# A change to a kernel

A Trainium2 kernel in raw Bass. Each change is traced through the code before it is run; then its result is given, and at the end why.

## The inputs

From the reference program:

~~~python
D_MODEL = 2048
BATCH = 1
SEQ = 256
DEPTH = 2
N_MIXERS = 2
N_RET_LAYERS = (DEPTH + 1) // 2
N_POOL_LAYERS = DEPTH // 2
EPS = 1e-6
N_RET_HEADS = 8
RET_QK_DIM = D_MODEL
RET_V_DIM = 2 * D_MODEL
RET_HEAD_QK = RET_QK_DIM // N_RET_HEADS
RET_HEAD_V = RET_V_DIM // N_RET_HEADS
RET_GATE_DIM = RET_V_DIM
RET_IN_COLS = 2 * RET_QK_DIM + RET_V_DIM + RET_GATE_DIM
RET_CHUNK = 128
ROPE_BASE = 10000.0
POOL_WIDTH = 2 * D_MODEL
POOL_WINDOWS = (2, 4, 8, 16)
POOL_GROUPS = len(POOL_WINDOWS)
POOL_GROUP_DIM = POOL_WIDTH // POOL_GROUPS
DEPTH_2 = 1
Q_BLOCK = 128
ROPE_THETA = 10000.0
NORM_EPS = 1e-6
MLA_HEADS = 8
MLA_NOPE_DIM = 128
MLA_ROPE_DIM = 64
MLA_V_DIM = 128
MLA_Q_LORA = 512
MLA_KV_LORA = 256
MLA_OUT = MLA_HEADS * MLA_V_DIM
DIFF_HEADS = 4
DIFF_HEAD_DIM = 128
DIFF_V_DIM = 2 * DIFF_HEAD_DIM
DIFF_W = DIFF_HEADS * 2 * DIFF_HEAD_DIM
DIFF_OUT = DIFF_HEADS * DIFF_V_DIM
MIX_WIDTH = MLA_OUT + DIFF_OUT
IN_WIDTH = sum(IN_SPLITS)
MEM_TOKENS = 256
X_HEADS = 4
def setup_inputs(seed=0):
    out = dict(first_inputs(seed))
    for name, value in second_inputs(seed + 1).items():
        if name != "x":
            out[name + "_2"] = value
    return out
def setup_inputs(seed=0):
    import zlib
    import numpy as np
    out = dict(_drawn_inputs(seed))
    spreads = {}
    factors = {'pool_b_grp': 5.028,
     'g_mix_2': 3.021,
     'g_q_lat_2': 8.0,
     'g_kv_lat_2': 8.0,
     'lambda_k1_2': 8.0,
     'g_diff_sub_2': 4.928,
     'g_xattn_2': 8.0,
     'g_mem_2': 8.0,
     'g_ffn_2': 4.295,
     'g_final_2': 2.738}
    for name, (base, spread) in spreads.items():
        noise = np.random.default_rng([zlib.crc32(name.encode()), seed]).standard_normal(out[name].shape)
        drawn = base * np.exp(spread * noise) if base else spread * noise
        out[name] = __import__('jax').numpy.asarray(drawn.astype(out[name].dtype))
    for name, factor in factors.items():
        out[name] = (out[name] * factor).astype(out[name].dtype)
    return out
~~~

## The kernel

This version passes the check below. Parts that the changes do not touch are left out, as marked.

~~~python
import math
from contextlib import ExitStack
import concourse.bass as bass
from concourse import mybir
import numpy as np
F32 = mybir.dt.float32
F32R = mybir.dt.float32r
I32 = mybir.dt.int32
ACT = mybir.ActivationFunctionType
ALU = mybir.AluOpType
AXX = mybir.AxisListType.X
P = 128
SEQ = 256
TT = SEQ // P
D = 2048
KT = D // P
NB = 512
UK = 4
RAW = 4
HS = 4
LS = 4
BK = 32
PAD = 16
EPS = 1e-6
# ... lines 25 to 29 left out
FC = FFN // NB
# ... lines 31 to 45 left out
class Pos:
    def __init__(self, at, i=None, step=0):
        self.at, self.i, self.step = at, i, step
    def __add__(self, n):
        return Pos(self.at + n, self.i, self.step)
    def __sub__(self, n):
        return Pos(self.at - n, self.i, self.step)
    def __mod__(self, m):
        assert self.step % m == 0
        return self.at % m
    def __floordiv__(self, m):
        assert self.step % m == 0
        return Pos(self.at // m, self.i, self.step // m)
    def value(self, times=1, plus=0):
        v = self.at * times + plus
        return v if self.i is None else self.i * (self.step * times) + v
class Steps:
    def __init__(self, eng, sem):
        self.eng, self.sem, self.pos = eng, sem, Pos(0)
    def mark(self, ins):
        ins.then_inc(self.sem, 1)
        self.pos = self.pos + 1
    def wait(self):
        self.eng.wait_ge(self.sem, self.pos.value())
# ... lines 70 to 76 left out
def build(nc, x, ret_w_in, ret_w_out, pool_w_in, pool_w_grp, pool_b_grp, pool_w_out, final_norm, mem, positions,
          w_in, w_uq, w_ukv, lambda_q1, lambda_k1, lambda_q2, lambda_k2, w_out, w_xq, w_xk, w_xv, w_xo,
          w_gate, w_up, w_down, g_final, x_turned, mem_turned, gains_a, gains_b,
          identity, ret_cos, ret_sin, decay, counts, inv_freq, out):
    with ExitStack() as ctx:
        def sb(name, shape, dt=F32):
            return ctx.enter_context(nc.sbuf_tensor(name, shape, dt))
        def sem(name):
            return ctx.enter_context(nc.semaphore(name))
        def stage(*tensors):
            with ExitStack() as st:
                made = [st.enter_context(nc.sbuf_tensor(t[0], t[1], t[2] if len(t) > 2 else F32)) for t in tensors]
            return made
        raw = sb("raw", [P, RAW, 2, 2, NB])
        hi = sb("hi", [P, HS, 2, NB], F32R)
        lo = sb("lo", [P, LS, 2, NB], F32R)
        X = sb("X", [P, TT, D])
# ... lines 94 to 99 stand in the diff
        al = sb("al", [P, 8, SEQ], F32R)
        mh, ml = stage(("mh", [P, 8, SEQ], F32R), ("ml", [P, 8, SEQ], F32R))
        lamb, invb, ang, turns, arg = stage(
            ("lamb", [P, 4, P]), ("invb", [P, 96]),
            ("ang", [P, TT, 96]), ("turns", [P, 2, TT, 96]), ("arg", [P, 2, TT, 96]))
        sb("mix_place", [P, 2 * 8 * SEQ])
        ident = sb("ident", [P, P])
        gain1 = sb("gain1", [P, P])
        gain2 = sb("gain2", [P, P])
        gain_in = sb("gain_in", [P, KT])
# ... lines 110 to 113 left out
        stat = sb("stat", [P, 128])
        junk = sb("junk", [P, NB])
# ... lines 116 to 118 left out
        SQ = stat[:, 0:8].rearrange("p (t c) -> p t c", t=TT)
        SS = stat[:, 8:10]
        MS = stat[:, 10:12]
        RS = stat[:, 12:14]
        RSK = stat[:, 14:16]
        R1 = stat[:, 16:18]
        R2 = stat[:, 18:20]
        RM = stat[:, 20:22]
        RQ = stat[:, 22:24]
        RKV = stat[:, 24:26]
        BN = stat[:, 26:38].rearrange("p (t s) -> p t s", t=TT)
        MV = stat[:, 38:46].rearrange("p (h t s) -> p h t s", h=2, t=TT)
        VR = stat[:, 46:50]
        GS = stat[:, 50:54]
        DS = stat[:, 54:62]
# ... lines 134 to 143 left out
        TOP = stat[:, 112:114]
# ... lines 145 to 174 left out
        mp, qn, mtmp, kn, mpT = stage(
            ("mp", [P, 2, TT, SEQ]), ("qn", [P, 2, TT, 384]), ("mtmp", [P, 2, TT * 2 * MLA_ROPE]),
            ("kn", [P, TT, 2, P]), ("mpT", [P, TT, SEQ]))
        xqn, xqT, xkn, xkT, memn, xv, memT = stage(
            ("xqn", [P, TT, NB]), ("xqT", [P, X_HEADS, SEQ]), ("xkn", [P, TT, NB]), ("xkT", [P, X_HEADS, SEQ]),
            ("memn", [P, TT, D]), ("xv", [P, TT, X_HEADS * X_D]), ("memT", [P, KT, SEQ]))
        xp, xpT = (memT[:, 8 * n:8 * (n + 1), :].rearrange("p (h t) s -> p h t s", h=X_HEADS) for n in range(2))
# ... lines 182 to 185 left out
        sg, fg, gfb, fblk, fT = stage(("sg", [P, TT, NB]), ("fg", [P, TT, NB]), ("gfb", [P, D]),
                                      ("fblk", [P, TT, 4, 4 * BK]), ("fT", [P, TT * 4, 4 * BK]))
        across = [nc.dram_tensor(f"across{n}", (TT * P, 4, 4 * BK), F32).ap() for n in range(2)]
        def bank(name):
            return ctx.enter_context(nc.psum_tensor(name, [P, NB], F32))
        pair = [[bank(f"job{p}{t}") for t in range(TT)] for p in range(2)]
        gbank = [bank(f"group{n}") for n in range(2)]
        abank = [bank(f"att{n}") for n in range(2)]
        raw_landed = [sem(f"raw_landed{n}") for n in range(RAW)]
        hi_ready, lo_ready, half_used = sem("hi_ready"), sem("lo_ready"), sem("half_used")
        drained = [sem("drained0"), sem("drained1")]
        group_filled, group_hi, group_done = sem("group_filled"), sem("group_hi"), sem("group_done")
        att_filled, att_read = sem("att_filled"), sem("att_read")
        ident_in = sem("ident_in")
        u_landed, m_mixed, m_high, m_low = sem("u_landed"), sem("m_mixed"), sem("m_high"), sem("m_low")
        t_blocked, t_out, t_in, t_high, t_low = sem("t_blocked"), sem("t_out"), sem("t_in"), sem("t_high"), sem("t_low")
        xt_high, xt_low, rk_ready, dq_ready = sem("xt_high"), sem("xt_low"), sem("rk_ready"), sem("dq_ready")
        mem_in, x_in = ([sem(f"{n}_in{c}") for c in range(4)] for n in ("mem", "x"))
        xT_in, memT_in = [sem(f"xT_in{c}") for c in range(5)], sem("memT_in")
# ... lines 205 to 210 stand in the diff
        squares, inverse, rms_ready, rs_both = sem("squares"), sem("inverse"), sem("rms_ready"), sem("rs_both")
        gn_inverse, gn_ready, gates = sem("gn_inverse"), sem("gn_ready"), sem("gates")
        lam_sums, lam_exp = sem("lam_sums"), sem("lam_exp")
        rope_arg, rope_ready, roped, w_roped, m_roped = (
            sem("rope_arg"), sem("rope_ready"), sem("roped"), sem("w_roped"), sem("m_roped"))
        maxes, probs, o_scaled = sem("maxes"), sem("probs"), sem("o_scaled")
        x_renewed, out_ready, stored = sem("x_renewed"), [sem("out_ready0"), sem("out_ready1")], sem("stored")
# ... lines 218 to 250 left out
        FU, FJ, FG, FQ = OUT4_U + 4, OUT4_J + 4, OUT4_G + 8, OUT4_Q + 8
# ... lines 252 to 257 left out
        DOWN_U, DOWN_J = FU - 4 + 12 * FC, FJ - 4 + 6 * FC
        DOWN_G, DOWN_Q = FG, FQ
        SQUARES = [0] + [int(v) for v in np.cumsum([8, 8, 8, 8, 8, 2, 2, 8, 8, 8, 8])]
# ... lines 261 to 271 left out
                return (2 * units + 1, 3 * units + 1, 4 * units + 1, 4 * units + 2)[c]
            return (2 * units, 3 * units, 4 * units, 4 * units + 1)[c]
        def rows_of(tile):
            return tile.rearrange("p b (k c) -> p k b c", c=BK)
        def tokens_of(dst, k):
            return dst[:, k, :].rearrange("p (b c) -> p b c", c=BK)
        def mixed_of(i):
# ... lines 279 to 284 stand in the diff
        def _(sp):
            def load(U, src, k=UK, n=NB):
                if not (U.i is None and U.at < RAW):
                    sp.wait_ge(lo_ready, U.value(2, -2 * RAW + 2))
                dst = raw[:, U % RAW].rearrange("p a b n -> p (a b) n")
                if n > NB:
                    dst = raw[:, U % RAW].rearrange("p a b n -> p a (b n)")
                sp.dma_start(dst[:, 0:k, 0:n], src).then_inc(raw_landed[U % RAW], 16)
            def rows(w, k0, col, n=NB, k=UK):
                return w[bass.ds(k0, k * P), bass.ds(col, n)].rearrange("(k p) n -> p k n", p=P)
            w_ret, w_ro, w_pi, w_po = ret_w_in[0], ret_w_out[0], pool_w_in[0], pool_w_out[0]
            w_grp = pool_w_grp[0].rearrange("g k n -> (g k) n")
# ... lines 297 to 303 stand in the diff
            def small_tables(u):
                if u == 0:
                    for c in range(4):
                        sp.dma_start(*columns(X, x, c)).then_inc(x_in[c], 16)
                elif u == 1:
                    for n, table in enumerate((ret_cos, ret_sin)):
                        sp.dma_start(rcs[:, n], table.rearrange("(t p) c -> p t c", p=P)).then_inc(rcs_in, 16)
                    sp.dma_start(ident[:, :], identity).then_inc(ident_in, 16)
                    decay_of(0)
                elif u == 2:
                    sp.dma_start(gain2[:, 0:G_DF + 2], gains_b).then_inc(gains2_in, 16)
                else:
                    for n, v in enumerate((lambda_q1, lambda_k1, lambda_q2, lambda_k2)):
                        sp.dma_start(lamb[:, n, :], v.broadcast_to([P, P])).then_inc(tab_in, 16)
                    sp.dma_start(invb[:, :], inv_freq.broadcast_to([P, 96])).then_inc(tab_in, 16)
                    sp.dma_start(posi[:, :], positions[0].rearrange("(t p) -> p t", p=P)).then_inc(tab_in, 16)
            def ret_turn(i):
                U, _, A = ret_at(i)
                first, h = i == 0, i
                for c in range(2):
                    for u in range(4):
                        if first and c == 0 and u == 0:
                            half = raw[:, 0].rearrange("p a b n -> p (a b) n")
                            turned_x(0, 2, 4)
                            sp.dma_start(half[:, 0:2, :], rows(w_ret, 0, h * NB, k=2)).then_inc(raw_first, 16)
                            turned_x(2, 2, 0)
                            sp.dma_start(half[:, 2:4, :], rows(w_ret, 256, h * NB, k=2)).then_inc(raw_landed[0], 16)
                        else:
                            if first and c == 0:
                                turned_x(4 * u, 4, u)
                            load(U + (4 * c + u), rows(w_ret, 512 * u, h * NB + D * c))
                        if first and c == 1:
                            small_tables(u)
                    if c == 0 and not first:
                        sp.wait_ge(att_read, (A - 4).value())
# ... lines 339 to 354 left out
            def pool_turn(i):
                U, J, _, _ = pool_at(i)
                first, g = i == 0, i
                for c in range(2):
                    for j in range(2):
                        for u in range(4):
                            load(U + (8 * c + 4 * j + u), rows(w_pi, 512 * u, g * POOL_GW + (2 * D * c + NB * j)))
                    if c == 0:
                        wait_drained(sp, J - (5 if i > 1 else 1))
                        if first:
                            sp.dma_start(cnt[:, :, :], counts.broadcast_to([P, POOL_GROUPS, PAD])).then_inc(cnt_in, 16)
                        sp.dma_start(bb[:, :], pool_b_grp[0, bass.ds(g, 1), :].broadcast_to([P, POOL_GW])).then_inc(bb_in, 16)
# ... lines 367 to 377 left out
            sp.dma_start(fnb, final_norm.rearrange("(a n) -> a n", a=1).broadcast_to([P, D])).then_inc(fn_in, 16)
# ... lines 379 to 384 left out
                    load(Pos(WU + 4 * j + u), rows(w_in[0], 512 * u, col, n), n=n)
            for j in range(4):
                load(Pos(MU + j), rows(w_uq[0], 0, 384 * j, 384), n=384)
            for u in range(2):
                load(Pos(MU + 4 + u), rows(w_ukv[0], 0, 2 * NB * u, 2 * NB, k=2), k=2, n=2 * NB)
            for j in range(4):
# ... lines 391 to 397 stand in the diff
                load(Pos(OUT3_U + n), rows(w_out[0], 512 * u, NB * j))
            for n, w in enumerate((w_xq, w_xk, w_xv)):
                for u in range(4):
                    load(Pos(XU + 4 * n + u), rows(w[0], 512 * u, 0))
            for j in range(4):
                load(Pos(OUT4_U + j), rows(w_xo[0], 0, NB * j))
            def ffn_turn(i, n):
# ... lines 405 to 408 left out
                if n == 0:
                    sp.wait_ge(half_used, 2 * FU)
                    sp.dma_start(gfb[:, :], g_final.rearrange("(a n) -> a n", a=1).broadcast_to([P, D])).then_inc(gf_in, 16)
# ... lines 412 to 416 left out
                    for j in range(4):
                        load(U + j, rows(w_down[0], c * NB - NB, NB * j))
            ffn_turn(0, 0)
            ffn_turn(1, 1)
            with sp.Fori(2, FC) as i:
                ffn_turn(i, 2)
# ... lines 423 to 432 stand in the diff
        def _(pool):
            def turn_across(n, blk, turned):
                pool.wait_ge(t_blocked, n + 1)
                if n >= 2:
                    pool.wait_ge(t_in, 64 * (n - 1))
                pool.dma_start(across[n % 2].rearrange("(t p) q c -> p t (q c)", p=P),
                               blk.rearrange("p t q c -> p t (q c)")).then_inc(t_out, 16)
                pool.wait_ge(t_out, 16 * (n + 1))
                for q in range(4):
                    pool.dma_start(turned[BK * q:BK * (q + 1), :, :],
                                   across[n % 2][:, q, :].rearrange("(b i) c -> i b c", i=BK)).then_inc(t_in, 16)
# ... lines 444 to 461 left out
            for i in range(FC):
                turn_across(NF + i, fblk[:, :, :, :], fT[:, :, :])
        @block.scalar
        def _(act):
            counted = Steps(act, squares)
            def sum_of_squares(src, n, to):
                if counted.pos.at:
                    counted.wait()
                counted.mark(act.activation(junk[:, 0:n], src, ACT.Square, accum_out=to))
            def split_hi(U, n=NB, halves=(0, 1), across=False):
                if U.i is None and U.at == 0:
                    act.wait_ge(raw_first, 16)
                else:
                    act.wait_ge(raw_landed[U % RAW], (U // RAW).value(16, 16))
                for h in halves:
                    if U.i is None and U.at == 0 and h == 1:
                        act.wait_ge(raw_landed[0], 16)
                    if not (U.i is None and U.at * 2 + h < HS):
                        act.wait_ge(half_used, U.value(2, h - HS + 1))
                    src = raw[:, U % RAW, :, h, :] if across else raw[:, U % RAW, h, :, 0:n]
                    act.activation(hi[:, (U.at * 2 + h) % HS, :, 0:n], src, ACT.Copy).then_inc(hi_ready, 1)
            def group_split(G, dst, k, gain=None, col=0):
                act.wait_ge(group_filled, G.value(plus=1))
                b = gbank[G % 2]
                if gain is None:
                    act.activation(dst[:, k:k + 2, :], b[:, :].rearrange("p (k s) -> p k s", k=2),
                                   ACT.Copy).then_inc(group_hi, 1)
                else:
                    act.activation(dst[:, k, :], b[:, 0:SEQ], ACT.Copy, scale=gain[:, col:col + 1])
                    act.activation(dst[:, k + 1, :], b[:, SEQ:2 * SEQ], ACT.Copy,
                                   scale=gain[:, col + 1:col + 2]).then_inc(group_hi, 1)
            def turned_high(n, turned, dst, k0):
                act.wait_ge(t_in, 64 * (n + 1))
                for k in range(4):
                    ins = act.activation(tokens_of(dst, k0 + k), rows_of(turned)[:, k], ACT.Copy,
                                         scale=gain_cur[:, k0 + k:k0 + k + 1])
                ins.then_inc(t_high, 1)
            def x_across(m, c, gain, col):
                act.wait_ge(t_in, 64 * (NX[m] + c + 1))
                for k in range(4):
                    ins = act.activation(tokens_of(xh, 4 * c + k), rows_of(xL[m][c])[:, k], ACT.Copy,
# ... lines 503 to 505 left out
                square(X, c)
            def copy_across(n, dst, turned, ready):
                act.wait_ge(t_in, 64 * (n + 1))
                act.activation(dst.rearrange("p k (b c) -> p k b c", c=BK), rows_of(turned), ACT.Copy).then_inc(ready, 1)
            def drain(J, U_end, dst, scale, func=ACT.Copy, n=NB):
                wait_job(act, U_end)
                for t in range(TT):
                    ins = act.activation(dst(t), pair[J % 2][t][:, 0:n], func, scale=scale[:, t:t + 1])
                ins.then_inc(drained[J % 2], 1)
            def square(src, c):
                for t in range(TT):
                    sum_of_squares(src[:, t, NB * c:NB * (c + 1)], NB, SQ[:, t, c:c + 1])
            def root(dst, src, n):
                act.wait_ge(inverse, n)
                act.activation(dst, src, ACT.Sqrt).then_inc(rms_ready, 1)
# ... lines 521 to 541 left out
            act.dma_start(gain1[:, 0:G_FN + KT], gains_a).then_inc(gains1_in, 16)
# ... lines 543 to 552 left out
            def first_scales():
# ... lines 554 to 557 left out
                act.wait_ge(rms_ready, 1)
                act.activation(RSK, RS, ACT.Copy, scale=RET_DK ** -0.5).then_inc(rsk_ready, 1)
                act.wait_ge(rsk_ready, 1)
            def ret_turn(i):
                U, J, _ = ret_at(i)
                first, last = i == 0, i == RET_PAIRS - 1
                def gate_job(U_end, J):
                    drain(J, U_end, lambda t: rz[:, 1, t, :], RS, ACT.Silu)
# ... lines 566 to 574 left out
                for u in range(4):
# ... lines 576 to 578 left out
                    if u == 1:
                        if not first:
                            act.wait_ge(t_low, TR + 2 * i - 1)
                        drain(J, U, lambda t: rqn[:, t, :], RS)
# ... lines 583 to 592 left out
                for u in range(4):
                    split_hi(U + u)
                    if u == 1:
                        drain(J, U, lambda t: rv[:, 0, t, :], RS)
# ... lines 597 to 603 left out
                for u in range(4):
                    split_hi(U + u)
                    if u == 1:
                        drain(J, U, lambda t: rv[:, 1, t, :], RS)
# ... lines 608 to 611 left out
                for u in range(4):
                    split_hi(U + u)
                    if u == 1:
                        drain(J, U, lambda t: rz[:, 0, t, :], RS, ACT.Silu)
                U, J = U + 4, J + 1
                act.wait_ge(gn_inverse, i + 1)
                act.activation(GS, VR, ACT.Sqrt).then_inc(gn_ready, 1)
# ... lines 619 to 632 left out
            act.wait_ge(rms_ready, 2)
            def pad_group(i, c):
# ... lines 635 to 638 left out
                act.activation(upad[:, :, PAD:].rearrange("p k (b c) -> p k b c", c=BK), rows_of(unT[c]),
                               ACT.Copy).then_inc(u_landed, 1)
            def mixed_high(i, c):
                act.wait_ge(m_mixed, 2 * i + c + 1)
                act.activation(mh[:, 4 * c:4 * c + 4, :], mixed_of(i)[:, :, PAD:], ACT.Copy).then_inc(m_high, 1)
            def pool_turn(i):
# ... lines 645 to 651 left out
                for u in range(4):
                    split_hi(U + u)
                    if u == 1:
                        drain(J, U, lambda t: un[:, 0, t, :], RS)
# ... lines 656 to 658 left out
                for u in range(4):
                    split_hi(U + u)
                    if u == 1:
                        drain(J, U, lambda t: un[:, 1, t, :], RS)
                        pad_group(i, 0)
                U, J = U + 4, J + 1
                for u in range(4):
                    split_hi(U + u)
                    if u == 1:
                        drain(J, U, lambda t: pz[:, 0, t, :], RS, ACT.Silu)
# ... lines 669 to 671 left out
                for j in range(2):
# ... lines 673 to 676 left out
                    if j == 0:
                        drain(J, U, lambda t: pz[:, 1, t, :], RS, ACT.Silu)
# ... lines 679 to 693 left out
            for n in range(2):
                act.wait_ge(x_renewed, 2 * n + 2)
# ... lines 696 to 702 left out
            drain(Pos(WJ), Pos(WU + 4), lambda t: wn[:, 0, t, :], RS)
# ... lines 704 to 712 left out
            def diff_out(h):
# ... lines 714 to 717 left out
                act.activation(o, abank[A % 2][:, :].rearrange("p (t n) -> p t n", t=TT), ACT.Copy).then_inc(att_read, 1)
# ... lines 719 to 721 left out
            for j in range(2, 8):
                J = Pos(WJ + j - 1)
                for u in range(4):
                    split_hi(Pos(WU + 4 * j + u), n=CKV_N if j == 7 else NB)
                    if u == 1:
# ... lines 727 to 729 left out
                        if j <= 4:
                            drain(J, U, lambda t: wn[:, (j - 1) % 2, t, :], RS)
                        elif j <= 6:
                            drain(J, U, lambda t: dvn[:, t, NB * (j - 5):NB * (j - 4)], RS)
                        else:
                            drain(J, U, lambda t: cqn[:, t, :], RS)
# ... lines 736 to 752 left out
            def drain_keys(j):
                J = Pos(MJ + 4 + j)
                act.wait_ge(half_used, 2 * (MU + 4) + j + 1)
# ... lines 756 to 765 left out
            drain(Pos(WJ + 7), Pos(WU + 32), lambda t: ckn[:, t, :], RS, n=CKV_N)
# ... lines 767 to 770 left out
            act.wait_ge(rms_ready, 5)
# ... lines 772 to 804 left out
            act.wait_ge(memT_in, 16)
# ... lines 806 to 812 left out
            act.wait_ge(rms_ready, 8)
            drain(Pos(XJ), Pos(XKU), lambda t: xqn[:, t, :], RS)
# ... lines 815 to 825 left out
            act.wait_ge(rms_ready, 9)
# ... lines 827 to 838 left out
            root(RS, MS, 10)
            act.wait_ge(rms_ready, 10)
            def hidden_high(I, dst):
                act.wait_ge(t_in, (I + (NF - TF)).value(64))
                act.activation(dst[:, 0:4, :].rearrange("p k (b c) -> p k b c", c=BK),
                               rows_of(fT[:, :, :]), ACT.Copy).then_inc(t_high, 1)
            def ffn_turn(i, n):
# ... lines 846 to 852 left out
                for u in range(4):
                    split_hi(U + u)
                    if u == 1:
                        if n == 1:
                            wait_drained(act, J - 1)
                        drain(J, U, lambda t: sg[:, t, :], RS, ACT.Silu)
                U = U + 4
                if n:
                    for j in range(4):
                        split_hi(U + j)
            ffn_turn(0, 0)
# ... lines 864 to 881 stand in the diff
        def _(dve):
            steps = Steps(dve, dve_step)
            def then(ins):
                steps.mark(ins)
                steps.wait()
            def split_lo(U, n=NB, halves=(0, 1), across=False):
                for h in halves:
                    dve.wait_ge(hi_ready, U.value(2, h + 1))
                    if not (U.i is None and U.at * 2 + h < LS):
                        dve.wait_ge(half_used, U.value(2, h - LS + 1))
                    src = raw[:, U % RAW, :, h, :] if across else raw[:, U % RAW, h, :, 0:n]
                    dve.tensor_tensor(lo[:, (U.at * 2 + h) % LS, :, 0:n], src,
                                      hi[:, (U.at * 2 + h) % HS, :, 0:n].bitcast(F32), ALU.subtract).then_inc(lo_ready, 1)
            def group_low(G, Q, dst, high, k, gain=None, col=0):
                dve.wait_ge(group_hi, Q.value(plus=1))
                b = gbank[G % 2]
                if gain is None:
                    dve.tensor_tensor(dst[:, k:k + 2, :], b[:, :].rearrange("p (k s) -> p k s", k=2),
                                      high[:, k:k + 2, :].bitcast(F32), ALU.subtract).then_inc(group_done, 1)
                else:
                    for n in range(2):
                        ins = dve.scalar_tensor_tensor(
                            dst[:, k + n, :], b[:, SEQ * n:SEQ * (n + 1)], gain[:, col + n:col + n + 1],
                            high[:, k + n, :].bitcast(F32), ALU.mult, ALU.subtract)
                    ins.then_inc(group_done, 1)
            def group_copy(G, dst):
                dve.wait_ge(group_filled, G.value(plus=1))
                dve.tensor_copy(dst, gbank[G % 2][:, :].rearrange("p (k s) -> p k s", k=2)).then_inc(group_done, 1)
            def turned_low(n, turned, dst, high, k0):
                dve.wait_ge(t_high, n + 1)
                for k in range(4):
                    ins = dve.scalar_tensor_tensor(tokens_of(dst, k0 + k), rows_of(turned)[:, k],
                                                   gain_cur[:, k0 + k:k0 + k + 1],
                                                   tokens_of(high, k0 + k).bitcast(F32), ALU.mult, ALU.subtract)
                ins.then_inc(t_low, 1)
            def x_crossed(m, c, gain, col):
                for k in range(4):
                    if k % 2 == 0:
                        dve.wait_ge(xt_high, 6 * m + 2 * c + k // 2 + 1)
                    ins = dve.scalar_tensor_tensor(tokens_of(xl, 4 * c + k), rows_of(xL[m][c])[:, k],
                                                   gain[:, col + 4 * c + k:col + 4 * c + k + 1],
                                                   tokens_of(xh, 4 * c + k).bitcast(F32), ALU.mult, ALU.subtract)
# ... lines 924 to 932 left out
            def accumulate(J, U_end, c):
                wait_job(dve, U_end)
                for t in range(TT):
                    xs = X[:, t, NB * c:NB * (c + 1)]
                    ins = dve.tensor_tensor(xs, pair[J % 2][t][:, :], xs, ALU.add)
                ins.then_inc(drained[J % 2], 1)
            def invert(n, width=D, sums=4, eps=EPS):
                dve.wait_ge(squares, SQUARES[n])
                then(dve.tensor_reduce(SS, SQ[:, :, 0:sums], AXX, ALU.add))
                then(dve.tensor_scalar(TOP, SS, 1.0 / width, eps, ALU.mult, ALU.add))
                dve.reciprocal(MS, TOP).then_inc(inverse, 1)
# ... lines 944 to 975 left out
            dve.memset(junk[:, :], 0.0).then_inc(cleared, 1)
# ... lines 977 to 1034 left out
            def head_out(hd, A):
                b = [abank[(A + t) % 2] for t in range(TT)]
                for t in range(TT):
                    dve.wait_ge(att_filled, (A + t).value(plus=1))
# ... lines 1039 to 1046 left out
                for t in range(TT):
                    dve.tensor_scalar(rg[:, hd, t, :], b[t][:, :], MV[:, hd, t, 0:1], None, ALU.subtract).then_inc(att_read, 1)
            def ret_turn(i):
# ... lines 1050 to 1109 left out
                for hd in range(2):
                    dve.wait_ge(att_filled, (A + hd).value(plus=1))
                    b = abank[(A + hd) % 2]
                    dve.tensor_tensor(sT[:, hd, 0:SEQ], b[:, 0:SEQ], dec[:, hd, :], ALU.mult)
                    dve.tensor_tensor(sT[:, hd, SEQ:3 * P], b[:, SEQ:3 * P], dec[:, hd, 0:P], ALU.mult).then_inc(att_read, 1)
# ... lines 1115 to 1125 left out
                dve.reciprocal(VR, VR).then_inc(gn_inverse, 1)
# ... lines 1127 to 1168 left out
            def mix(i, c):
# ... lines 1170 to 1174 left out
                dve.tensor_tensor(to[:, :, near], to[:, :, near], upad[:, :, near], ALU.subtract).then_inc(m_mixed, 1)
            def mixed_low(i, c):
                dve.wait_ge(m_high, 2 * i + c + 1)
                dve.tensor_tensor(ml[:, 4 * c:4 * c + 4, :], mixed_of(i)[:, :, PAD:],
                                  mh[:, 4 * c:4 * c + 4, :].bitcast(F32), ALU.subtract).then_inc(m_low, 1)
# ... lines 1180 to 1262 left out
            dve.wait_ge(rms_ready, 3)
            dve.wait_ge(fn_in, 16)
            for c in range(4):
                for t in range(TT):
                    xs = X[:, t, NB * c:NB * (c + 1)]
                    ins = dve.scalar_tensor_tensor(xs, xs, R1[:, t:t + 1], fnb[:, NB * c:NB * (c + 1)], ALU.mult, ALU.mult)
                ins.then_inc(x_renewed, 1)
# ... lines 1270 to 1272 left out
            dve.wait_ge(rms_ready, 4)
            dve.tensor_tensor(RS, R1, R2, ALU.mult).then_inc(rs_both, 1)
            def rope2(src, tiles, n, half, c0, tmp, dst=None):
                T = tiles.stop - tiles.start
# ... lines 1277 to 1286 left out
            def rope_block(j, t):
# ... lines 1288 to 1292 left out
                rope2(src[:, t:t + 1], slice(t, t + 1), 4, 64, 0, wtmp).then_inc(w_roped, 1)
# ... lines 1294 to 1296 left out
            def softmax_max(A, n, scale):
                dve.wait_ge(att_filled, A + 1)
                then(dve.tensor_reduce(MX[:, n % 4, :], abank[A % 2][:, :].rearrange("p (t k) -> p t k", t=TT), AXX, ALU.max))
                dve.tensor_scalar(MX[:, n % 4, :], MX[:, n % 4, :], -scale, None, ALU.mult).then_inc(maxes, 1)
# ... lines 1301 to 1367 left out
            dve.wait_ge(squares, SQUARES[7])
            then(dve.tensor_scalar(DI, DS, 1.0 / DIFF_V, 1e-5, ALU.mult, ALU.add))
            dve.reciprocal(DI, DI).then_inc(inverse, 1)
# ... lines 1371 to 1373 left out
            dve.wait_ge(rms_ready, 7)
# ... lines 1375 to 1445 left out
            dve.wait_ge(rms_ready, 10)
# ... lines 1447 to 1452 left out
            def hidden_blocks(I):
                dve.wait_ge(t_out, (I + (NF - TF)).value(16))
# ... lines 1455 to 1458 left out
            def hidden_low(I, dst, high):
                dve.wait_ge(t_high, I.value())
                dve.tensor_tensor(dst[:, 0:4, :].rearrange("p k (b c) -> p k b c", c=BK),
                                  rows_of(fT[:, :, :]),
                                  high[:, 0:4, :].rearrange("p k (b c) -> p k b c", c=BK).bitcast(F32),
                                  ALU.subtract).then_inc(t_low, 1)
            def ffn_turn(i, n):
                U, J, I, _ = ffn_at(None if n == 0 else i)
                if n:
# ... lines 1468 to 1473 left out
                    else:
                        accumulate(J - 1, U, 3)
# ... lines 1476 to 1484 left out
                if n:
# ... lines 1486 to 1489 left out
                    hidden_blocks(I)
                    for j in range(1, 4):
                        if j > 1:
                            split_lo(U + j)
                        accumulate(J + j, U + j, j - 1)
            ffn_turn(0, 0)
# ... lines 1496 to 1525 stand in the diff
                if start and not (J.i is None and J.at < 2):
                    pe.wait_ge(drained[J % 2], (J // 2).value())
                for h in halves:
                    if groups is not None:
                        pe.wait_ge(filled, (groups[h] if isinstance(groups, tuple) else groups + h).value(plus=1))
                    H = U.at * 2 + h
                    first, last = start and h == halves[0], stop and h == halves[-1]
                    pe.wait_ge(hi_ready, U.value(2, h + 1))
                    for k in range(2):
                        for t in range(TT):
                            kt, ts = k0 + 2 * h + k, slice(P * t, P * (t + 1))
                            o, w = pair[J % 2][t][:, 0:n], hi[:, H % HS, k, 0:n]
                            pe.matmul(o, oh[:, kt, ts], w, start=first and k == 0, stop=False)
                            pe.matmul(o, ol[:, kt, ts], w, start=False, stop=False)
                    pe.wait_ge(lo_ready, U.value(2, h + 1))
                    for k in range(2):
                        for t in range(TT):
                            kt, ts = k0 + 2 * h + k, slice(P * t, P * (t + 1))
                            ins = pe.matmul(pair[J % 2][t][:, 0:n], oh[:, kt, ts], lo[:, H % LS, k, 0:n],
                                            start=False, stop=last and k == 1)
                    ins.then_inc(half_used, 1)
            def group_free(G):
                if not (G.i is None and G.at < 2):
                    pe.wait_ge(group_done, G.value(plus=-1))
            def att_free(A):
                if A.at >= 2:
                    pe.wait_ge(att_read, A.value(plus=-1))
# ... lines 1553 to 1584 left out
            def ret_turn(i):
# ... lines 1586 to 1603 left out
                for j in range(2):
                    for u in range(4):
                        unit(U + u, J, xh, xl, 4 * u, start=u == 0, stop=u == 3)
                        if u == 2 - j:
                            wait_drained(pe, JV - 2 + j)
                            if j == 0:
                                pe.wait_ge(att_read, (A + 2).value())
# ... lines 1611 to 1620 left out
            def out_and_turn(U, J, G, units, oh=ah, ol=al, k0=0, awaited=lambda j, u: None, behind=lambda n: None,
                             order=None, turned=None, crossing=False):
                order = order or [(j, u) for j in range(4) for u in range(units)]
                for n, (j, u) in enumerate(order):
                    if turned is not None and j == 0:
                        pe.wait_ge(t_low, turned - 1 + u)
                    unit(U + n, J + j, oh, ol, k0 + 4 * u, start=u == 0, stop=u == units - 1, groups=awaited(j, u))
# ... lines 1628 to 1841 left out
            def ffn_turn(i, n):
# ... lines 1843 to 1845 left out
                else:
                    for u in range(4):
                        unit(U + u, J, xh, xl, 4 * u, start=u == 0, stop=u == 3)
                U, J = U + 4, J + 1
                for u in range(4):
                    unit(U + u, J, xh, xl, 4 * u, start=u == 0, stop=u == 3)
                U, J = U + 4, J + 1
                if n:
                    pe.wait_ge(t_low, I.value())
                    for j in range(4):
                        unit(U + j, J + j, ah, al, 0, start=True, stop=True)
            ffn_turn(0, 0)
# ... lines 1858 to 1866 stand in the diff
        "g_final_2"]
_GAINS_A = ["ret_norm", "ret_gn", "pool_norm", "pool_scale", "final_norm"]
# ... lines 1869 to 1879 stand in the diff
def shape_constants():
    import numpy as np
    f = np.float32
    half = RET_DK // 2
    inv = (f(10000.0) ** (-np.arange(half, dtype=f) / f(half))).astype(f)
    ret_ang = np.arange(SEQ, dtype=f)[:, None] * inv[None, :]
    lg = np.log1p(-np.exp2(-5.0 - np.arange(RET_HEADS, dtype=np.float64)))
    diff = np.arange(SEQ)[None, :] - np.arange(P)[:, None]
    decay = np.where(diff >= 0, np.exp(np.maximum(diff, 0)[None] * lg[:, None, None]), 0.0)
    counts = np.array([[1.0 / min(t + 1, w) for t in range(PAD)] for w in POOL_WINDOWS])[None]
    inv2 = [f(10000.0) ** (-np.arange(0, d, 2, dtype=f) / f(d)) for d in (DIFF_D, MLA_ROPE)]
    return {
        "identity": np.eye(P, dtype=f),
        "ret_cos": np.cos(ret_ang).astype(f),
        "ret_sin": np.sin(ret_ang).astype(f),
        "decay": decay.astype(f),
        "counts": counts.astype(f),
        "inv_freq": np.concatenate(inv2).astype(f)[None, :],
    }
def kernel(**inputs):
# ... lines 1900 to 1905 left out
    given = [(n, _np.ascontiguousarray(inputs[n])) for n in _INS]
    given += list(turned_inputs(inputs).items()) + list(shape_constants().items())
# ... lines 1908 to 1910 left out
    args.append(nc.dram_tensor("out_0", (1, SEQ, D), _mybir.dt.float32, kind="ExternalOutput").ap())
# ... lines 1912 to 1914 left out
~~~

## The check

Each version is built for the chip and then run in the instruction-level simulator with its race detector on. The run must end, and the outputs must be finite and agree with the reference within bounds. A version can fail by a data race, a semaphore race, a deadlock, NaN or inf, wrong values, a read of memory that it has not written, or a refusal by the build. The simulator fills memory that was never written with NaN and refuses most reads of bytes that still belong to an earlier tile.

## Change 1, to the kernel above

~~~diff
--- before.py
+++ after.py
@@ -94,6 +94,7 @@
         xh, xl = stage(("xh", [P, KT, SEQ], F32R), ("xl", [P, KT, SEQ], F32R))
         qnT, qrT, knT, vm = stage(("qnT", [P, 8, SEQ]), ("qrT", [P, 4, SEQ]), ("knT", [P, 8, SEQ]),
                                   ("vm", [P, TT, 1024]))
+        hi_kept, lo_kept = stage(("hi_kept", [P, HS, 2, NB], F32R), ("lo_kept", [P, LS, 2, NB], F32R))
         sb("operand_place", [P, 2 * KT * SEQ])
         xT, = stage(("xT", [P, KT, SEQ]))
         ah = sb("ah", [P, 8, SEQ], F32R)
@@ -205,6 +206,7 @@
         cleared = sem("cleared")
         x_high, x_low, mem_high, mem_low = sem("x_high"), sem("x_low"), sem("mem_high"), sem("mem_low")
         raw_first = sem("raw_first")
+        half_done, half_summed = sem("half_done"), sem("half_summed")
         gains2_in, gains1_in, tab_in, rcs_in = sem("gains2_in"), sem("gains1_in"), sem("tab_in"), sem("rcs_in")
         dec_in, bb_in, cnt_in, fn_in, gf_in = sem("dec_in"), sem("bb_in"), sem("cnt_in"), sem("fn_in"), sem("gf_in")
         rsk_ready, dve_step = sem("rsk_ready"), sem("dve_step")
@@ -279,6 +281,8 @@
             return wsum if i % 2 else wmix
         def wait_job(eng, U_end):
             eng.wait_ge(half_used, U_end.value(2))
+        def half_bank(c):
+            return pair[(DOWN_J + c) % 2][c // 2]
         def wait_drained(eng, J):
             eng.wait_ge(drained[J % 2], (J // 2).value(plus=1))
         @block.sync
@@ -297,7 +301,7 @@
             def columns(dst, src, c):
                 return dst[:, :, NB * c:NB * (c + 1)], src[0].rearrange("(t p) d -> p t d", p=P)[:, :, NB * c:NB * (c + 1)]
             def turned_x(k, n, c):
-                sp.dma_start(xT[:, k:k + n, :], x_turned[P * k:P * (k + n), :].rearrange("(k p) s -> p k s", p=P)
+                sp.dma_start(xT[:, k:k + n, :], x_turned[:, k:k + n, :]
                              ).then_inc(xT_in[c], 16)
             def decay_of(h):
                 sp.dma_start(dec[:, :, :], decay[bass.ds(h * 2, 2)].rearrange("h p c -> p h c")).then_inc(dec_in, 16)
@@ -391,7 +395,7 @@
                 for u in range(2):
                     load(Pos(OUTD_U + 2 * j + u), rows(w_out[0], MLA_HEADS * MLA_V + 512 * u, NB * j))
             sp.wait_ge(group_filled, DO_G[3] + 1)
-            sp.dma_start(memT[:, :, :], mem_turned.rearrange("(k p) s -> p k s", p=P)).then_inc(memT_in, 16)
+            sp.dma_start(memT[:, :, :], mem_turned).then_inc(memT_in, 16)
             for c in range(4):
                 sp.dma_start(*columns(memn, mem, c)).then_inc(mem_in[c], 16)
             for n, (j, u) in enumerate(OUT3_ORDER):
@@ -423,10 +427,14 @@
             for j in range(4):
                 load(Pos(DOWN_U + j), rows(w_down[0], (FC - 1) * NB, NB * j))
             out_v = out[0].rearrange("(t p) d -> p t d", p=P)
-            for c in range(4):
-                for t in range(TT):
+            for t in range(TT):
+                for n in range(4):
+                    c = (0, 1, 2, 3)[n] if t == 0 else (0, 1, 3, 2)[n]
                     cols = slice(NB * c, NB * (c + 1))
-                    sp.wait_ge(out_ready[t], c + 1)
+                    if t == 1 and c in (1, 2):
+                        sp.wait_ge(out_ready[1], c)
+                    else:
+                        sp.wait_ge(out_ready[0], (c + 1) if t == 0 else (5 if c == 0 else 6))
                     sp.dma_start(out_v[:, t, cols], X[:, t, cols]).then_inc(stored, 16)
             sp.wait_ge(stored, 16 * 4 * TT)
         @block.gpsimd
@@ -864,18 +872,27 @@
             ffn_turn(1, 1)
             with act.Fori(2, FC) as i:
                 ffn_turn(i, 2)
-            split_hi(Pos(DOWN_U))
+            def kept_hi(n):
+                act.wait_ge(raw_landed[(DOWN_U + n) % RAW], 16 * ((DOWN_U + n) // RAW + 1))
+                if n == 0:
+                    act.wait_ge(half_used, 2 * (DOWN_U - 4))
+                for h in range(2):
+                    act.activation(hi_kept[:, 2 * n + h], raw[:, (DOWN_U + n) % RAW, h], ACT.Copy).then_inc(hi_ready, 1)
+            kept_hi(0)
             hidden_high(Pos(TF + FC), mh)
-            split_hi(Pos(DOWN_U + 1))
-            for j in range(2, 4):
-                split_hi(Pos(DOWN_U + j))
-            for c in range(4):
-                wait_drained(act, Pos(DOWN_J + c))
-                square(X, c)
-            root(RS, MS, 11)
+            kept_hi(1)
+            split_hi(Pos(DOWN_U + 2))
+            split_hi(Pos(DOWN_U + 3))
+            act.activation(junk[:, 0:1], VR[:, 0:1], ACT.Sqrt)
+            for t in range(TT):
+                for c in range(4):
+                    act.wait_ge(half_summed, 4 * t + c + 1)
+                    sum_of_squares(X[:, t, NB * c:NB * (c + 1)], NB, SQ[:, t, c:c + 1])
+                act.wait_ge(inverse, 11 + t)
+                act.activation(RS[:, t:t + 1], MS[:, t:t + 1], ACT.Sqrt).then_inc(rms_ready, 1)
+            act.wait_ge(rms_ready, 12)
             act.wait_ge(x_renewed, 5)
-            act.wait_ge(rms_ready, 11)
-            for c in range(4):
+            for c in (1, 2):
                 xs = X[:, 1, NB * c:NB * (c + 1)]
                 act.activation(xs, xs, ACT.Copy, scale=RS[:, 1:2]).then_inc(out_ready[1], 1)
         @block.vector
@@ -1496,30 +1513,55 @@
             ffn_turn(1, 1)
             with dve.Fori(2, FC) as i:
                 ffn_turn(i, 2)
-            split_lo(Pos(DOWN_U))
+            def kept_lo(n):
+                for h in range(2):
+                    dve.wait_ge(hi_ready, 2 * (DOWN_U + n) + h + 1)
+                    dve.tensor_tensor(lo_kept[:, 2 * n + h], raw[:, (DOWN_U + n) % RAW, h],
+                                      hi_kept[:, 2 * n + h].bitcast(F32), ALU.subtract).then_inc(lo_ready, 1)
+            def add_half(t, c):
+                dve.wait_ge(half_done, 4 * t + c + 1)
+                xs = X[:, t, NB * c:NB * (c + 1)]
+                dve.tensor_tensor(xs, half_bank(c)[:, :], xs, ALU.add).then_inc(half_summed, 1)
+            def invert_half(t):
+                dve.wait_ge(squares, SQUARES[10] + 4 * t + 4)
+                then(dve.tensor_reduce(SS[:, t:t + 1], SQ[:, t, :], AXX, ALU.add))
+                then(dve.tensor_scalar(TOP[:, t:t + 1], SS[:, t:t + 1], 1.0 / D, EPS, ALU.mult, ALU.add))
+                dve.reciprocal(MS[:, t:t + 1], TOP[:, t:t + 1]).then_inc(inverse, 1)
+            def norm_half(t, c):
+                xs = X[:, t, NB * c:NB * (c + 1)]
+                dve.scalar_tensor_tensor(xs, xs, RS[:, t:t + 1], gfb[:, NB * c:NB * (c + 1)],
+                                         ALU.mult, ALU.mult).then_inc(out_ready[0], 1)
+            kept_lo(0)
             hidden_low(Pos(TF + FC), ml, mh)
-            split_lo(Pos(DOWN_U + 1))
+            kept_lo(1)
             accumulate(Pos(DOWN_J - 1), Pos(DOWN_U), 3)
-            def times_g(c):
-                dve.wait_ge(squares, SQUARES[10] + TT * (c + 1))
-                for t in range(TT):
-                    xs = X[:, t, NB * c:NB * (c + 1)]
-                    ins = dve.tensor_tensor(xs, xs, gfb[:, NB * c:NB * (c + 1)], ALU.mult)
-                return ins
+            split_lo(Pos(DOWN_U + 2))
+            add_half(0, 0)
+            split_lo(Pos(DOWN_U + 3))
+            for c in range(1, 4):
+                add_half(0, c)
+            add_half(1, 0)
+            invert_half(0)
             dve.wait_ge(gf_in, 16)
-            for j in range(4):
-                if 1 <= j < 3:
-                    split_lo(Pos(DOWN_U + j + 1))
-                accumulate(Pos(DOWN_J + j), Pos(DOWN_U + j + 1), j)
-                if j:
-                    times_g(j - 1)
-            invert(11)
-            times_g(3).then_inc(x_renewed, 1)
+            dve.wait_ge(rms_ready, 11)
+            norm_half(0, 0)
+            norm_half(0, 1)
+            add_half(1, 1)
+            norm_half(0, 2)
+            norm_half(0, 3)
+            add_half(1, 2)
+            dve.wait_ge(squares, SQUARES[10] + 7)
+            for c in range(3):
+                xs = X[:, 1, NB * c:NB * (c + 1)]
+                ins = dve.tensor_tensor(xs, xs, gfb[:, NB * c:NB * (c + 1)], ALU.mult)
+            ins.then_inc(x_renewed, 1)
+            add_half(1, 3)
+            invert_half(1)
+            dve.wait_ge(rms_ready, 12)
             dve.wait_ge(x_renewed, 5)
-            dve.wait_ge(rms_ready, 11)
-            for c in range(4):
-                xs = X[:, 0, NB * c:NB * (c + 1)]
-                dve.tensor_scalar(xs, xs, RS[:, 0:1], None, ALU.mult).then_inc(out_ready[0], 1)
+            xs = X[:, 1, 0:NB]
+            dve.tensor_scalar(xs, xs, RS[:, 1:2], None, ALU.mult).then_inc(out_ready[0], 1)
+            norm_half(1, 3)
         @block.tensor
         def _(pe):
             def unit(U, J, oh, ol, k0, start=False, stop=False, n=NB, groups=None, filled=group_done, halves=(0, 1)):
@@ -1858,9 +1900,27 @@
             ffn_turn(1, 1)
             with pe.Fori(2, FC) as i:
                 ffn_turn(i, 2)
+            def half_unit(t, c):
+                U, ts, o = DOWN_U + c, slice(P * t, P * (t + 1)), half_bank(c)[:, :]
+                if t == 0 and c < 2:
+                    wait_drained(pe, Pos(DOWN_J - 2 + c))
+                if t == 1:
+                    pe.wait_ge(half_summed, c + 1)
+                for h in range(2):
+                    H = 2 * c + h if c < 2 else (2 * U + h) % HS
+                    wh, wl = (hi_kept[:, H], lo_kept[:, H]) if c < 2 else (hi[:, H], lo[:, H])
+                    pe.wait_ge(hi_ready, 2 * U + h + 1)
+                    for k in range(2):
+                        pe.matmul(o, mh[:, 2 * h + k, ts], wh[:, k], start=h == 0 and k == 0, stop=False)
+                        pe.matmul(o, ml[:, 2 * h + k, ts], wh[:, k], start=False, stop=False)
+                    pe.wait_ge(lo_ready, 2 * U + h + 1)
+                    for k in range(2):
+                        ins = pe.matmul(o, mh[:, 2 * h + k, ts], wl[:, k], start=False, stop=h == 1 and k == 1)
+                ins.then_inc(half_done, 1)
             pe.wait_ge(t_low, TF + FC)
-            for j in range(4):
-                unit(Pos(DOWN_U + j), Pos(DOWN_J + j), mh, ml, 0, start=True, stop=True)
+            for t in range(TT):
+                for c in range(4):
+                    half_unit(t, c)
 _INS = ["x", "ret_w_in", "ret_w_out", "pool_w_in", "pool_w_grp", "pool_b_grp", "pool_w_out", "final_norm",
         "mem_2", "positions_2", "w_in_2", "w_uq_2", "w_ukv_2", "lambda_q1_2", "lambda_k1_2", "lambda_q2_2",
         "lambda_k2_2", "w_out_2", "w_xq_2", "w_xk_2", "w_xv_2", "w_xo_2", "w_gate_2", "w_up_2", "w_down_2",
@@ -1869,11 +1929,13 @@
 _GAINS_B = ["g_mix_2", "g_xattn_2", "g_mem_2", "g_ffn_2", "g_q_lat_2", "g_kv_lat_2", "g_diff_sub_2"]
 def turned_inputs(inputs):
     import numpy as np
+    def turned(a):
+        return np.ascontiguousarray(np.asarray(a)[0].T.reshape(KT, P, SEQ).transpose(1, 0, 2))
     def columns(names):
         return np.ascontiguousarray(np.concatenate([np.asarray(inputs[n]).reshape(-1, P) for n in names]).T)
     return {
-        "x_turned": np.ascontiguousarray(np.asarray(inputs["x"])[0].T),
-        "mem_turned": np.ascontiguousarray(np.asarray(inputs["mem_2"])[0].T),
+        "x_turned": turned(inputs["x"]),
+        "mem_turned": turned(inputs["mem_2"]),
         "gains_a": columns(_GAINS_A),
         "gains_b": columns(_GAINS_B),
     }
~~~

### Trace

1. The hunks in order.
 - A new `stage` for `hi_kept`, `lo_kept`, `[P, 4, 2, 512]` F32R each, before `sb("operand_place", ...)`.
 - New semaphores `half_done`, `half_summed`.
 - New helper `half_bank(c)`, which is `pair[(DOWN_J + c) % 2][c // 2]`.
 - `turned_x` and the `memT` load read host arrays now laid out `[P, KT, SEQ]`.
 - The output stores run by `t` and wait on `out_ready` differently.
 - Scalar engine tail: `kept_hi(0)`, `hidden_high`, `kept_hi(1)`, two `split_hi`, then squares and roots per token half.
 - Vector engine tail: `kept_lo`, `add_half`, `invert_half`, `norm_half`, with the `split_lo` calls left for units 2 and 3.
 - Tensor engine tail: `half_unit(t, c)` replaces the four `unit` calls.
 - `turned_inputs` writes the new layout.

2. Space and aliasing of `hi_kept`, `lo_kept`. `stage` closes its own stack, so its tensors share bytes with what is allocated next. Each is 4·2·512·4 B = 16 KiB, 32 KiB together. `xh`, `xl` are each 16·256·4 B = 16 KiB, and `operand_place` is 2·16·256·4 B = 32 KiB. So `hi_kept` lies on `xh`, `lo_kept` on `xl`, and nothing grows.

3. Is `xh` still being read when `kept_hi(0)` writes? `DOWN_U` is `FU - 4 + 12 * FC`. Turn 0 takes 8 units and each later turn 12: gate, up, then down of the previous block. The last turn's gate and up units are DOWN_U-12 to DOWN_U-5, and its down units, DOWN_U-4 to DOWN_U-1, use `ah`, `al`. `act.wait_ge(half_used, 2 * (DOWN_U - 4))` therefore passes only once the last reader of `xh` and `xl` has completed. The increment rides on the matmul itself, which the Trainium skill's PSUM page names as the completion signal. `kept_lo` follows through `hi_ready`. The overlay is ordered.

4. Host layout. `a[0].T` is `[2048, 256]`, reshaped to `(16, 128, 256)` and transposed to `(128, 16, 256)`. Element (p, k, s) is row 128k+p, just what `"(k p) s -> p k s"` gave. `x_turned[:, k:k + n, :]` and the whole `mem_turned` match their destinations. How the DRAM shapes are declared is in lines left out; they stand beside `given`, which carries the arrays. No fault shows here.

5. Banks for `half_unit`. c = 0 and 2 take the two banks of parity DOWN_J, c = 1 and 3 those of the other parity. For t = 0, c < 2 the wait is `wait_drained(pe, Pos(DOWN_J - 2 + c))`, covering both banks of each parity, since one `drained` increment follows both token reads. For t = 1, `half_summed` ≥ c+1 means that (0, c) was read out. `start` is set only on the group's first matmul, and each bank holds one open group. The banks are sound.

6. Who raises `half_used` now? The printed `unit` ends each half with `ins.then_inc(half_used, 1)`. `half_unit` ends with `ins.then_inc(half_done, 1)` and touches `half_used` nowhere. The four tail `unit` calls, which gave 8 increments, are gone. The final value of `half_used` is thus what units 0 to DOWN_U-1 give. At two per unit this is 2·DOWN_U, agreeing with `accumulate(Pos(DOWN_J - 1), Pos(DOWN_U), 3)`, whose `wait_job` asks for exactly 2·DOWN_U.

7. Which remaining waits ask for more? The scalar engine still calls `split_hi(Pos(DOWN_U + 2))`. That function, printed whole, runs `act.wait_ge(half_used, U.value(2, h - HS + 1))` because `U.at * 2 + h` is far above HS. With U = DOWN_U+2, h = 0, HS = 4, the value is 2·DOWN_U + 4 + 0 − 4 + 1 = 2·DOWN_U + 1. For h = 1 it is 2·DOWN_U + 2, and for DOWN_U+3 it is +3 and +4. The formula takes half 2·DOWN_U to be the slot's previous user, and that half is now in `hi_kept`, counted by no `half_used` increment.

8. Could something else lift `half_used` by one? Some tensor lines are left out, but they precede the tail. A surplus there would shift every `wait_job`, whose thresholds are `U_end.value(2)`, and the drains would read unfinished banks. `drain_keys` with `2 * (MU + 4) + j + 1` keeps the same count through the `across` units. The old tail also needed the count exact. So 2·DOWN_U is the ceiling, and the wait lacks one increment.

9. Follow the other engines to the stop.
 - The scalar engine passes `kept_hi(0)`, `hidden_high`, `kept_hi(1)`, then stops at `half_used` ≥ 2·DOWN_U+1.
 - The vector engine does `kept_lo(0)`, `hidden_low`, `kept_lo(1)`, the `accumulate`, then `split_lo(Pos(DOWN_U + 2))`, which first waits `hi_ready` ≥ 2·DOWN_U+5. Only 2·DOWN_U+4 has been given, so it stops; its own `half_used` wait, also 2·DOWN_U+1, would be next.
 - The tensor engine passes `half_unit(0, 0)` and `half_unit(0, 1)` on kept operands, each adding one to `half_done`, then stops in `half_unit(0, 2)` at `hi_ready` ≥ 2·DOWN_U+5.
 - The sync engine stops at its first `out_ready[0]` wait.
 Nobody left can raise `half_used`.

10. Anything failing before that? `kept_hi` waits `raw_landed` at 16·((DOWN_U+n)//RAW + 1), as `split_hi` does; the loads need `lo_ready` up to 2·DOWN_U for unit DOWN_U+3, and those increments come. The operands `wh[:, k]` are `[P, 512]` F32R in SBUF, written before each `hi_ready` or `lo_ready` wait passes. `mh`, `ml` are ordered by `pe.wait_ge(t_low, TF + FC)`. Nothing earlier goes wrong.

11. The tail behind the stop, briefly. `invert_half(0)` waits `SQUARES[10] + 4`, matching four squares per half. `out_ready[0]` for t = 1 reaches 5 with c = 0 and 6 with c = 3, after four from t = 0. `x_renewed` reaches 5 after the three products. These agree, but are never reached.

12. Weighing. The overlay, banks and layout hold. One fault is certain on every schedule: `split_hi(Pos(DOWN_U + 2))` waits for a `half_used` value that `half_unit` no longer produces, and three other engines then wait behind it. The forecast is a deadlock, after the second kept unit.

Verdict before the run: it deadlocks (chance of passing: 3 in 100).

### Result

The version deadlocked.

~~~text
DeadlockException: Deadlock detected!
simulate(): machine quiescent with 42 timeline(s) still parked — deadlock:
  core 0 I-18145: parked on SemWait { wait: SyncWait { sync_type: semaphore, id: 104, ant_name: Some("hi_ready"), wait_mode: sem_ge_imm, wait_value: Some(881), wait_reg: None }, receive_overhead_ns: 29 }
  core 0 I-181
~~~

## Trying a fix

Steps 7 and 9 found it. The parked wait for `hi_ready` 881 is 2·DOWN_U+5, so DOWN_U is 438: `half_used` ends at 876, while `split_hi(Pos(DOWN_U + 2))` asks for 877. The cut message shows no more. `split_lo` repeats the slip; both must skip the four kept halves.

~~~diff
--- before.py
+++ after.py
@@ -477,5 +477,5 @@
                     counted.wait()
                 counted.mark(act.activation(junk[:, 0:n], src, ACT.Square, accum_out=to))
-            def split_hi(U, n=NB, halves=(0, 1), across=False):
+            def split_hi(U, n=NB, halves=(0, 1), across=False, kept=0):
                 if U.i is None and U.at == 0:
                     act.wait_ge(raw_first, 16)
@@ -486,5 +486,5 @@
                         act.wait_ge(raw_landed[0], 16)
                     if not (U.i is None and U.at * 2 + h < HS):
-                        act.wait_ge(half_used, U.value(2, h - HS + 1))
+                        act.wait_ge(half_used, U.value(2, h - HS + 1 - kept))
                     src = raw[:, U % RAW, :, h, :] if across else raw[:, U % RAW, h, :, 0:n]
                     act.activation(hi[:, (U.at * 2 + h) % HS, :, 0:n], src, ACT.Copy).then_inc(hi_ready, 1)
@@ -882,6 +882,6 @@
             hidden_high(Pos(TF + FC), mh)
             kept_hi(1)
-            split_hi(Pos(DOWN_U + 2))
-            split_hi(Pos(DOWN_U + 3))
+            split_hi(Pos(DOWN_U + 2), kept=4)
+            split_hi(Pos(DOWN_U + 3), kept=4)
             act.activation(junk[:, 0:1], VR[:, 0:1], ACT.Sqrt)
             for t in range(TT):
@@ -902,9 +902,9 @@
                 steps.mark(ins)
                 steps.wait()
-            def split_lo(U, n=NB, halves=(0, 1), across=False):
+            def split_lo(U, n=NB, halves=(0, 1), across=False, kept=0):
                 for h in halves:
                     dve.wait_ge(hi_ready, U.value(2, h + 1))
                     if not (U.i is None and U.at * 2 + h < LS):
-                        dve.wait_ge(half_used, U.value(2, h - LS + 1))
+                        dve.wait_ge(half_used, U.value(2, h - LS + 1 - kept))
                     src = raw[:, U % RAW, :, h, :] if across else raw[:, U % RAW, h, :, 0:n]
                     dve.tensor_tensor(lo[:, (U.at * 2 + h) % LS, :, 0:n], src,
@@ -1536,7 +1536,7 @@
             kept_lo(1)
             accumulate(Pos(DOWN_J - 1), Pos(DOWN_U), 3)
-            split_lo(Pos(DOWN_U + 2))
+            split_lo(Pos(DOWN_U + 2), kept=4)
             add_half(0, 0)
-            split_lo(Pos(DOWN_U + 3))
+            split_lo(Pos(DOWN_U + 3), kept=4)
             for c in range(1, 4):
                 add_half(0, c)
~~~

The four halves now wait for `half_used` 873 to 876, exactly the completion of halves 872 to 875, the real previous users of their `hi` and `lo` slots. All four values are reached and none is too low. No space is added. The tail behind the stop now runs for the first time: its counts agree, but the lone `Sqrt` into `junk[:, 0:1]` carries no increment before the first square rewrites `junk`, a possible hidden race. Chance of passing: 71 in 100.

The patched version failed with a data race.

~~~text
RaceCondition: Single-core race (core 0)
WRITE(junk) without proper synchronization with prior op WRITE(junk) which is Activation instruction #1378, but this WRITE is only synchronized with Activation instructions through #1375.
Prior Instruction I-3887 : ACT Activation out=[dt.float32@junk_set:[[512, 128], [1, 1]]] in=[dt.float32@stat_set+46:[[128, 128], [1, 1]], 0, 1, 0] func=ActivationFunctionType.Sqrt 
Current Instruction I-3890 : ACT Activation wait:S[squares]>=68 out=[dt.float32@junk_set:[[512, 128], [1, 512]], dt.float32@stat_set:[[128, 128], [1, 1]]] in=[dt.float32@X_set:[[4096, 128], [1, 512]], 0, 1, 0] func=ActivationFunctionType.Square  update:S[squares]++1
~~~

### A second try, on top of the first

The first fault is gone: the run passed the old stop, and one that it hid now shows. Instruction I-3887 is the added `act.activation(junk[:, 0:1], VR[:, 0:1], ACT.Sqrt)`, scalar instruction 1378, with no increment. I-3890 is the first tail square, writing all 512 columns of `junk`. `counted.wait()` asks `squares` ≥ 68, the sum of the first ten entries of `SQUARES`, reached before the tail. The wait on `half_summed` does not follow the `Sqrt` either, so the square is synchronized only through instruction 1375. A repair can put the `Sqrt`'s own completion before the square. Counting it in `squares` would shift every tail threshold, so it gets a semaphore of its own, waited for once. The other tail squares already wait for their predecessor.

~~~diff
--- before.py
+++ after.py
@@ -207,5 +207,5 @@
         x_high, x_low, mem_high, mem_low = sem("x_high"), sem("x_low"), sem("mem_high"), sem("mem_low")
         raw_first = sem("raw_first")
-        half_done, half_summed = sem("half_done"), sem("half_summed")
+        half_done, half_summed, junk_free = sem("half_done"), sem("half_summed"), sem("junk_free")
         gains2_in, gains1_in, tab_in, rcs_in = sem("gains2_in"), sem("gains1_in"), sem("tab_in"), sem("rcs_in")
         dec_in, bb_in, cnt_in, fn_in, gf_in = sem("dec_in"), sem("bb_in"), sem("cnt_in"), sem("fn_in"), sem("gf_in")
@@ -884,5 +884,6 @@
             split_hi(Pos(DOWN_U + 2), kept=4)
             split_hi(Pos(DOWN_U + 3), kept=4)
-            act.activation(junk[:, 0:1], VR[:, 0:1], ACT.Sqrt)
+            act.activation(junk[:, 0:1], VR[:, 0:1], ACT.Sqrt).then_inc(junk_free, 1)
+            act.wait_ge(junk_free, 1)
             for t in range(TT):
                 for c in range(4):
~~~

The square now starts only after the `Sqrt` has raised its semaphore, so the two writes of `junk` are ordered. The wait cannot block, since its single increment comes from the instruction just before it, and no other count moves. One more semaphore is used. The rest of the tail, `norm_half`, the products and the stores, still has to run; its orders were recounted and agree, which leaves a modest risk. Chance of passing: 86 in 100.

The patched version passed the check.

The pass confirms both waits together and the tail's counts in the simulator; the patched version was not run on a chip. The patch cures the faults. No printed line reads `junk` after these writes, so as far as the printed code shows, the second fault could not change an output: the added wait orders two scratch writes. A scratch column of its own for the `Sqrt` would also do. One correction: 68 is not "the sum of the first ten entries of `SQUARES`". It is `SQUARES[10]`, the sum of the first ten counts given to `np.cumsum`.

## Why change 1 failed

The rule comes from the code: a wait needs a count that some increment supplies. Before the change, units DOWN_U and DOWN_U+1 raised `half_used` by four and so met these waits. A chip would hang too, since nothing else there raises the semaphore; the Trainium skill's page on debugging hangs lists an unsatisfiable semaphore wait as a cause.

The second fault has its rule in the race report: when the scalar engine writes the same bytes twice, the second write needs before it a wait from which the earlier write's completion follows, or an explicit drain, and program order is not taken for it. Before the change no `Sqrt` wrote `junk` in the tail, and every write by `sum_of_squares` after the first waited through `counted`.

The trace in hindsight. Steps 6 and 7 decided it, and step 9's stop holds. Step 8 argued from printed waits that left-out tensor lines give no surplus; the deadlock bears this out. Step 4 left the DRAM shape declarations open; the patched version passed with them. The trace did not examine `act.activation(junk[:, 0:1], VR[:, 0:1], ACT.Sqrt)`, which the deadlock hid and the first try's run reported as a race. Step 11's later counts stand in the patched version unchanged.

To carry over. When some uses of a ring move to separate buffers and a new semaphore, recompute every remaining ring wait that derives its threshold from the unit index, and check that the old semaphore still reaches it. Check also that each new write to a shared scratch tensor in SBUF is covered, before the next write there, by a wait from which its completion follows or by an explicit drain.
